# A change to a kernel

A Trainium2 kernel in raw Bass. Each change is traced through the code before it is run; then its result is given, and at the end why.

## The inputs

From the reference program:

~~~python
D_MODEL = 1024
BATCH = 1
SEQ = 1024
DEPTH = 1
DEC_BATCH = 8
DEC_SEQ = 16
PAST_LEN = 1024
CHUNK = 64
HEAD_DIM = 64
WINDOW = 128
WIN_CHUNKS = WINDOW // CHUNK
WIN_ROWS = WIN_CHUNKS * CHUNK
BAND = (WIN_CHUNKS + 1) * CHUNK
A_HEADS = 8
A_KV_HEADS = 2
A_GROUP = A_HEADS // A_KV_HEADS
A_WIDTH = A_HEADS * HEAD_DIM
A_KV_COLS = A_KV_HEADS * HEAD_DIM
B_HEADS = 4
B_V_DIM = 2 * HEAD_DIM
B_WIDTH = B_HEADS * B_V_DIM
B_QK_COLS = B_HEADS * 2 * HEAD_DIM
MIX_WIDTH = A_WIDTH + B_WIDTH
PLE_DIM = 256
Q_BLOCK = 128
NORM_EPS = 1e-6
SUBLN_EPS = 1e-5
NEG_INF = -1e30
IN_SIZES = (A_WIDTH, A_KV_COLS, A_KV_COLS, A_WIDTH, B_QK_COLS, B_QK_COLS, B_WIDTH, B_WIDTH)
IN_COLS = sum(IN_SIZES)
SPLIT_AT = tuple(int(c) for c in np.cumsum(IN_SIZES)[:-1])
kernel_name = 'hymba_swa_sink_diffattn_alibi_streaming_step'
_drawn_inputs = setup_inputs
def setup_inputs(seed: int = 0) -> dict:
    key = jax.random.key(seed)
    ks = jax.random.split(key, 24)
    f = jnp.float32
    n = lambda k, shape, s=1.0: (jax.random.normal(k, shape, f) * s).astype(f)
    return {
        'x_prompt': n(ks[0], (BATCH, SEQ, D_MODEL)),
        'x_sample': n(ks[1], (DEC_BATCH, DEC_SEQ, D_MODEL)),
        'cache_a_k': n(ks[2], (DEPTH, DEC_BATCH, WIN_ROWS, A_KV_HEADS, HEAD_DIM)),
        'cache_a_v': n(ks[3], (DEPTH, DEC_BATCH, WIN_ROWS, A_KV_HEADS, HEAD_DIM)),
        'cache_b_k': n(ks[4], (DEPTH, DEC_BATCH, PAST_LEN, B_HEADS, 2 * HEAD_DIM)),
        'cache_b_v': n(ks[5], (DEPTH, DEC_BATCH, PAST_LEN, B_HEADS, B_V_DIM)),
        'p_prompt': n(ks[6], (DEPTH, BATCH, SEQ, PLE_DIM)),
        'p_sample': n(ks[7], (DEPTH, DEC_BATCH, DEC_SEQ, PLE_DIM)),
        'pre_norm_g': 1.0 + n(ks[8], (DEPTH, D_MODEL), 0.05),
        'post_norm_g': 1.0 + n(ks[9], (DEPTH, D_MODEL), 0.05),
        'w_in': n(ks[10], (DEPTH, D_MODEL, IN_COLS), D_MODEL ** -0.5),
        'a_sinks': n(ks[11], (DEPTH, A_HEADS), 0.5),
        'b_lambda_q1': n(ks[12], (DEPTH, HEAD_DIM), 0.1),
        'b_lambda_k1': n(ks[13], (DEPTH, HEAD_DIM), 0.1),
        'b_lambda_q2': n(ks[14], (DEPTH, HEAD_DIM), 0.1),
        'b_lambda_k2': n(ks[15], (DEPTH, HEAD_DIM), 0.1),
        'b_subln_g': 1.0 + n(ks[16], (DEPTH, B_V_DIM), 0.05),
        'w_out': n(ks[17], (DEPTH, MIX_WIDTH, D_MODEL), MIX_WIDTH ** -0.5),
        'w_gate': n(ks[18], (DEPTH, D_MODEL, D_MODEL), D_MODEL ** -0.5),
        'w_ple': n(ks[19], (DEPTH, PLE_DIM, D_MODEL), PLE_DIM ** -0.5),
        'ple_norm_g': 1.0 + n(ks[20], (DEPTH, D_MODEL), 0.05),
    }
def setup_inputs(seed=0):
    import zlib
    import numpy as np
    out = dict(_drawn_inputs(seed))
    spreads = {}
    factors = {'a_sinks': 5.123, 'b_lambda_q2': 8.0, 'ple_norm_g': 3.191}
    for name, (base, spread) in spreads.items():
        noise = np.random.default_rng([zlib.crc32(name.encode()), seed]).standard_normal(out[name].shape)
        drawn = base * np.exp(spread * noise) if base else spread * noise
        out[name] = __import__('jax').numpy.asarray(drawn.astype(out[name].dtype))
    for name, factor in factors.items():
        out[name] = (out[name] * factor).astype(out[name].dtype)
    return out
~~~

## The kernel

This version passes the check below. Parts that the changes do not touch are left out, as marked.

~~~python
from contextlib import ExitStack
import numpy as np
import concourse.bass as bass
from concourse import mybir
F32 = mybir.dt.float32
F32R = mybir.dt.float32r
ALU = mybir.AluOpType
ACT = mybir.ActivationFunctionType
AX_X = mybir.AxisListType.X
P = 128
D = 1024
KT = D // P
SEQ = 1024
NT = SEQ // P
DEC = 8
DSEQ = 16
TOK = SEQ + DEC * DSEQ
TT = TOK // P
NCH = 3
RUN = TOK // NCH
PAST = 1024
CHUNK = 64
NCHUNK = SEQ // CHUNK
BAND = 3 * CHUNK
WIN = 2 * CHUNK
HD = 64
AG = 4
BH = 4
PLE = 256
PKT = PLE // P
ROWS = 5 * P
LAMBDA_INIT = 0.2
EPS = 1e-6
SUB_EPS = 1e-5
# ... lines 35 to 41 left out
G_KV = NZ // 2
G_Q = G_KV + NKV
G_IN = NB_IN // 2
def wait(eng, sem, value):
    if not isinstance(value, int) or value > 0:
        eng.wait_ge(sem, value)
def pipeline(eng, lags, pieces, period):
    most, end = max(lags), pieces[-1][0]
    def tick(group, newest, piece=None):
        for i, lag in enumerate(lags):
            at = newest - lag
            g = group + at // period
            if isinstance(g, int):
                steps = next((s for last, s in pieces if g < last), None) if g >= 0 else None
            else:
                steps = piece
            if steps and steps[i]:
                steps[i](g, at % period)
    first = 0
    for last, steps in pieces:
        start = min(first - (-(most + 2) // period), last)
        if last - start == 1:
            start = last
        for g in range(first, start):
            for r in range(period):
                tick(g, r)
        if start < last:
            with eng.Fori(start, last) as g:
                for r in range(period):
                    tick(g, r, steps)
        first = last
    for extra in range(most):
        tick(end, extra)
def stages(eng, last, period, steps):
    pipeline(eng, [lag for lag, _ in steps], [(last, [step for _, step in steps])], period)
def encoder_step(nc, xT, pT, w_in, w_out, w_gate, w_ple, gains, lam_in, sinks, tables,
# ... lines 78 to 80 left out
    with ExitStack() as whole:
        qo = whole.enter_context(nc.sbuf_tensor("qo", [P, 8, TOK], F32))
        consts = whole.enter_context(nc.sbuf_tensor("consts", [P, 2 * P], F32))
        ident = consts[:, 0:P]
        ones = consts[:, P:2 * P]
        gain = whole.enter_context(nc.sbuf_tensor("gain", [P, gains.shape[1]], F32))
        g_pre, g_post, g_ple, g_sub = gain[:, 0:8], gain[:, 8:16], gain[:, 16:24], gain[:, 24:25]
        with ExitStack() as attention:
            kT = attention.enter_context(nc.sbuf_tensor("kT", [P, 5, TOK], F32))
            v_tok = attention.enter_context(nc.sbuf_tensor("v_tok", [P, TT, ROWS], F32))
# ... lines 91 to 98 stand in the diff
    def __init__(self, nc, ctx, phase):
        self.nc, self.ctx, self.phase = nc, ctx, phase
    def sb(self, name, shape, dtype=F32):
        return self.ctx.enter_context(self.nc.sbuf_tensor(f"{self.phase}_{name}", shape, dtype))
    def ps(self, name, shape):
        return self.ctx.enter_context(self.nc.psum_tensor(f"{self.phase}_{name}", shape, F32))
    def sem(self, name):
        return self.ctx.enter_context(self.nc.semaphore(f"{self.phase}_{name}"))
class Rsqrt:
    STEPS = 5
    def __init__(self, mk, name, rows, cols, width, eps, places=None):
        if places is None:
            places = [mk.sb(f"{name}_{what}", [rows, cols])[:] for what in ("mean", "root", "guess", "rstd")]
        self.v, self.s, self.y, self.out = places
        self.by_dve = mk.sem(name + "_dve")
        self.by_act = mk.sem(name + "_act")
        self.width, self.eps = width, eps
    def mean(self, dve, total):
        dve.tensor_scalar(self.v, total, 1.0 / self.width, self.eps, ALU.mult, ALU.add).then_inc(self.by_dve, 1)
    def scalar(self, act, before=0):
        act.wait_ge(self.by_dve, self.STEPS * before + 1)
        act.activation(self.s, self.v, ACT.Sqrt).then_inc(self.by_act, 1)
    def invert(self, dve, before=0):
        done = self.STEPS * before
        dve.wait_ge(self.by_act, before + 1)
        dve.reciprocal(self.y, self.s).then_inc(self.by_dve, 1)
        dve.wait_ge(self.by_dve, done + 2)
        dve.scalar_tensor_tensor(out=self.s, in0=self.y, scalar=-0.5, in1=self.y,
                                 op0=ALU.mult, op1=ALU.mult).then_inc(self.by_dve, 1)
        dve.wait_ge(self.by_dve, done + 3)
        dve.tensor_tensor(self.v, self.s, self.v, ALU.mult).then_inc(self.by_dve, 1)
        dve.wait_ge(self.by_dve, done + 4)
        dve.scalar_tensor_tensor(out=self.out, in0=self.v, scalar=1.5, in1=self.y,
                                 op0=ALU.add, op1=ALU.mult).then_inc(self.by_dve, 1)
        dve.wait_ge(self.by_dve, done + 5)
    def vector(self, dve, total, before=0):
        self.mean(dve, total)
        self.invert(dve, before)
def three_passes(pe, out, w_hi, w_lo, x_hi, x_lo, start, stop):
    pe.matmul(out, w_hi, x_hi, start=start, stop=False)
    pe.matmul(out, w_hi, x_lo, start=False, stop=False)
    return pe.matmul(out, w_lo, x_hi, start=False, stop=stop)
def run(x, n):
    return x[:, n * RUN:(n + 1) * RUN]
def by_runs(x):
    return x.rearrange("p (n c) -> p n c", n=NCH)
def project(nc, xT, w_in, gains, tables, z_dram, vnew_dram, kT_out, vT_out,
            ka_cache, va_cache, rolled_k, rolled_v, qo, kT, v_tok, consts, gain):
    ident, ones, g_pre = consts[:, 0:P], consts[:, P:2 * P], gain[:, 0:8]
    with ExitStack() as ctx:
        mk = Maker(nc, ctx, "in")
        x_hi, x_lo = mk.sb("x_hi", [P, KT, TOK], F32R), mk.sb("x_lo", [P, KT, TOK], F32R)
        w_raw = [mk.sb(f"w_raw{s}", [P, KT, P]) for s in range(2)]
        w_hi = [mk.sb(f"w_hi{s}", [P, KT, P], F32R) for s in range(2)]
        w_lo = [mk.sb(f"w_lo{s}", [P, KT, P], F32R) for s in range(2)]
        squares = [mk.sb(f"squares{s}", [P, TOK]) for s in range(2)]
# ... lines 155 to 160 stand in the diff
        acc = [mk.ps(f"acc{s}", [P, NCH, 512]) for s in range(2)]
        small = mk.ps("small", [P, 2, 512])
        consts_in, gain_in = mk.sem("consts_in"), mk.sem("gain_in")
        x_in = [mk.sem(f"x_in{k}") for k in range(KT)]
        w_in_sem = [mk.sem(f"w_in{s}") for s in range(2)]
# ... lines 166 to 172 stand in the diff
        sums, diag_done, spread, rms_done = mk.sem("sums"), mk.sem("diag"), mk.sem("spread"), mk.sem("rms_done")
        v_turned, v_copied = mk.sem("v_turned"), mk.sem("v_copied")
        sigmoid, silu = mk.sem("sigmoid"), mk.sem("silu")
        def acc_runs(r):
            return acc[r][:, :, 0:RUN]
# ... lines 178 to 190 stand in the diff
            stages(sp, G_IN, 2, [(0, load)])
            sp.dma_start(rolled_k, ka_cache[:, :, DSEQ:WIN]).then_inc(rolled, 16)
            sp.dma_start(rolled_v, va_cache[:, DSEQ:WIN, :]).then_inc(rolled, 16)
            sp.wait_ge(v_copied, NKV * 3)
            sp.dma_start(vnew_dram, v_tok[:, TT - 1, :]).then_inc(vnew_stored, 16)
# ... lines 196 to 200 left out
        def _(act):
            def high(g, r):
                act.wait_ge(w_in_sem[r], 16 * (g + 1))
                wait(act, product, 2 * g + r - 1)
                act.activation(w_hi[r][:], w_raw[r][:], ACT.Copy).then_inc(w_hi_done, 1)
# ... lines 206 to 223 stand in the diff
                if r == 0:
                    return
                for j, (t0, n) in enumerate(((0, 4), (4, 4), (8, 1))):
                    act.wait_ge(v_turned, 3 * (g - G_KV) + j + 1)
                    act.activation(v_tok[:, t0:t0 + n, bass.ds((g - G_KV) * P, P)],
                                   small[:, j % 2, 0:n * P].rearrange("p (t c) -> p t c", t=n),
                                   ACT.Copy).then_inc(v_copied, 1)
            def store_kv(g, r):
                act.wait_ge(evacuated, 2 * g + r + 1)
                if r == 0:
                    act.dma_start(kT_out[g - G_KV], kT[:, g - G_KV, :]).then_inc(stored[0], 16)
                else:
                    act.dma_start(vT_out[g - G_KV], tmp[1][:]).then_inc(stored[1], 16)
            def gate(g, r):
                act.wait_ge(evacuated, 2 * g + r + 1)
                wait(act, stored[r], 16 * g)
                act.activation(squares[r][:], tmp[r][:], ACT.Sigmoid).then_inc(sigmoid, 1)
            def store_z(g, r):
                act.wait_ge(silu, 2 * g + r + 1)
                act.dma_start(z_dram[2 * g + r], squares[r][:]).then_inc(stored[r], 16)
            pipeline(act, (0, 2, 2), [(G_KV, (first_high, gate, store_z)), (G_Q, (high, copy_v, store_kv)),
# ... lines 245 to 251 stand in the diff
                                   ALU.subtract).then_inc(w_lo_done, 1)
            def swish(g, r):
                pool.wait_ge(sigmoid, 2 * g + r + 1)
                pool.tensor_tensor(squares[r][:], tmp[r][:], squares[r][:], ALU.mult).then_inc(silu, 1)
            pipeline(pool, (0, 2), [(G_KV, (low, swish)), (G_IN, (low, None))], 2)
        @block.tensor
        def _(pe):
            def multiply(g, r):
                pe.wait_ge(w_lo_done, 2 * g + r + 1)
                wait(pe, evacuated, 2 * g + r - 1)
                for k in range(KT):
                    if isinstance(g, int) and g == 0:
# ... lines 264 to 279 stand in the diff
                                          start=True, stop=True).then_inc(spread, 1)
                    for n in range(NCH):
                        last = three_passes(pe, acc[r][:, n, 0:RUN], w_hi[r][:, k, :], w_lo[r][:, k, :],
                                            run(x_hi[:, k, :], n), run(x_lo[:, k, :], n),
                                            start=(k == 0), stop=(k == KT - 1))
                last.then_inc(product, 1)
            def turn_v(g, r):
# ... lines 287 to 289 left out
                for j, (t0, n) in enumerate(((0, 4), (4, 4), (8, 1))):
                    wait(pe, v_copied, 3 * (g - G_KV) + (0, -1, 1)[j])
                    for t in range(n):
                        last = pe.transpose(small[:, j % 2, t * P:(t + 1) * P],
                                            tmp[1][:, (t0 + t) * P:(t0 + t + 1) * P], ident)
                    last.then_inc(v_turned, 1)
# ... lines 296 to 302 stand in the diff
                                         in1=x_hi[:, k, :].bitcast(F32), op0=ALU.mult,
# ... lines 304 to 313 stand in the diff
                dve.tensor_scalar(diag[:, t * P:(t + 1) * P], ident, norm.out[:, t:t + 1], None,
                                  ALU.mult).then_inc(diag_done, 1)
            for n in range(NCH):
                dve.wait_ge(spread, n + 1)
                dve.tensor_copy(run(rms[:], n), small[:, n % 2, 0:RUN]).then_inc(rms_done, 1)
            dve.wait_ge(rms_done, NCH)
            def out_z(g, r):
                dve.wait_ge(product, 2 * g + r + 1)
                wait(dve, silu, 2 * g + r - 1)
                dve.tensor_tensor(by_runs(tmp[r][:]), acc_runs(r), by_runs(rms[:]), ALU.mult).then_inc(evacuated, 1)
            def out_kv(g, r):
                dve.wait_ge(product, 2 * g + r + 1)
                if r == 0:
                    to = kT[:, g - G_KV, :]
                else:
# ... lines 329 to 333 left out
                    to = tmp[1][:]
                dve.tensor_tensor(by_runs(to), acc_runs(r), by_runs(rms[:]), ALU.mult).then_inc(evacuated, 1)
            def out_q(g, r):
                dve.wait_ge(product, 2 * g + r + 1)
                dve.scalar_tensor_tensor(out=by_runs(qo[:, 2 * (g - G_Q) + r, :]), in0=acc_runs(r), scalar=SCALE,
                                         in1=by_runs(rms[:]), op0=ALU.mult, op1=ALU.mult).then_inc(evacuated, 1)
            pipeline(dve, (0,), [(G_KV, (out_z,)), (G_Q, (out_kv,)), (G_IN, (out_q,))], 2)
            dve.wait_ge(evacuated, NB_IN)
class Ahead:
    def __init__(self, nc, ctx, lam_in, sinks, tables, kb_cache, vb_cache, ka_cache, va_cache, vnew_dram):
        mk = Maker(nc, ctx, "ahead")
        self.strip = mk.sb("strip", [P, SEQ])
        self.band = mk.sb("band", [P, AG, BAND])
        self.sink = mk.sb("sink", [P, AG + 1])
# ... lines 348 to 354 stand in the diff
        self.kb, self.vb = [mk.sb("kb0", [P, BH, PAST])], [mk.sb("vb0", [P, PAST // P, BH * P])]
        self.neg_lam, self.load_lambda, self.lambda_vector, self.lambda_scalar = neg_lambda(mk, lam_in)
# ... lines 357 to 376 left out
def neg_lambda(mk, lam_in):
# ... lines 378 to 383 left out
    def vector(dve):
        dve.wait_ge(arrived, 16)
        dve.tensor_tensor(prod[:], vec[:, 0:4:2, :], vec[:, 1:4:2, :], ALU.mult).then_inc(by_dve, 1)
        dve.wait_ge(by_dve, 1)
        dve.reduce_sum(dots[:], prod[:], axis=AX_X).then_inc(by_dve, 1)
        dve.wait_ge(by_act, 1)
        dve.tensor_scalar(exps[:, 0:1], exps[:, 0:1], LAMBDA_INIT, None, ALU.add).then_inc(by_dve, 1)
        dve.wait_ge(by_dve, 3)
        dve.tensor_tensor(out[:], exps[:, 1:2], exps[:, 0:1], ALU.subtract).then_inc(by_dve, 1)
        dve.wait_ge(by_dve, 4)
    def scalar(act):
# ... lines 395 to 408 stand in the diff
        inv = [mk.sb(f"inv{p}", [P, 2]) for p in range(4)]
# ... lines 410 to 428 stand in the diff
            return [(b, min(4, t + 1 - 4 * b)) for b in range(1 + (t >= 4))]
        block = ctx.enter_context(nc.Block())
        @block.sync
        def _(sp):
            ahead.load_tables(sp)
            ahead.load_keys(sp, 0, 0)
            ahead.load_values(sp, 0, 0)
        @block.gpsimd
        def _(pool):
            for p in range(2):
                for m in range(2):
                    pool.memset(slot[p][m][:], 0.0).then_inc(padded, 1)
# ... lines 441 to 448 left out
        def _(pe):
            def scores(h, t):
# ... lines 451 to 458 left out
            def turn(h, t):
                pe.wait_ge(weighted, 8 * h + t + 1)
                for b, n in banks(t):
                    count = PER_HEAD * h + banks_before[t] + b
                    wait(pe, block_out, count - 1)
                    side = (banks_before[t] + b) % 2
                    for j in range(n):
                        k = 4 * b + j
                        last = pe.transpose(blocks[:, side, j * P:(j + 1) * P],
                                            prob[t % 4][:, 0, k * P:(k + 1) * P], ident)
# ... lines 469 to 494 stand in the diff
                dve.tensor_scalar(nmax[t % 2][:, m:m + 1], top[t % 2][:, m:m + 1], -1.0, None,
                                  ALU.mult).then_inc(max_ready, 1)
            def bias(h, t):
                item = 8 * h + t
                if t == 0 and not (isinstance(h, int) and h == 0):
                    dve.wait_ge(biased, 2 * item)
                    dve.tensor_scalar(strip[:], strip[:], 0.25, None, ALU.mult).then_inc(stripped, 1)
                    dve.wait_ge(stripped, h)
                n = (t + 1) * P
                wait(dve, block_ready, PER_HEAD * h + (banks_before[t - 3] if t >= 3 else
                                                       banks_before[t + NT - 3] - PER_HEAD))
                dve.wait_ge(scored, 2 * item + 1)
                dve.memset(waited[:], 0.0)
                for m in range(2):
# ... lines 509 to 511 left out
                    dve.tensor_tensor_reduce(prob[t % 4][:, m, 0:n], score[m][:, 0:n], strip[:, SEQ - n:SEQ],
                                             1.0, LOWEST, ALU.add, ALU.max,
                                             top[t % 2][:, m:m + 1]).then_inc(biased, 1)
                negate(item, t, 1)
            def weigh(h, t):
                item = 8 * h + t
                dve.wait_ge(exp_done, 2 * item + 2)
                dve.reciprocal(inv[t % 4][:], norm[t % 2][:]).then_inc(inv_done, 1)
                dve.wait_ge(inv_done, item + 1)
                dve.scalar_tensor_tensor(out=coef[:], in0=inv[t % 4][:, 1:2], scalar=neg_lam[:, 0:1],
                                         in1=norm[t % 2][:, 0:1], op0=ALU.mult, op1=ALU.mult).then_inc(coef_done, 1)
                dve.wait_ge(coef_done, item + 1)
                n = (t + 1) * P
                dve.scalar_tensor_tensor(out=prob[t % 4][:, 0, 0:n], in0=prob[t % 4][:, 1, 0:n],
                                         scalar=coef[:, 0:1], in1=prob[t % 4][:, 0, 0:n],
# ... lines 527 to 548 stand in the diff
            def clear(h, t):
                wait(act, av_done, 8 * h + t - 1)
                for b, n in banks(t):
# ... lines 552 to 554 left out
                    act.activation(turned[t % 2][:, 4 * b:4 * b + n, :],
                                   blocks[:, side, 0:n * P].rearrange("p (k c) -> p k c", k=n),
                                   ACT.Copy).then_inc(block_out, 1)
            def exponent(h, t):
                item = 8 * h + t
                wait(act, weighted, item - 1)
                n = (t + 1) * P
                for m in range(2):
                    act.wait_ge(max_ready, 2 * item + m + 1)
# ... lines 564 to 590 stand in the diff
        nsink = mk.sb("nsink", [P, AG])
        slot = [mk.sb(f"slot{p}", [P, AG, P]) for p in range(2)]
        prob = [mk.sb(f"prob{p}", [P, AG, 2 * P]) for p in range(2)]
        turned = [mk.sb(f"turned{p}", [P, 2, AG * P]) for p in range(2)]
# ... lines 595 to 597 left out
        over = [mk.sb(f"over{p}", [P, AG]) for p in range(2)]
        sink_e = [mk.sb(f"sink_e{p}", [P, AG]) for p in range(2)]
        norm = [mk.sb(f"norm{p}", [P, AG]) for p in range(2)]
# ... lines 601 to 615 stand in the diff
            return CHUNK * r, BAND
        block = ctx.enter_context(nc.Block())
        @block.gpsimd
        def _(pool):
            for p in range(2):
                pool.memset(slot[p][:], 0.0).then_inc(padded, 1)
                pool.memset(prob[p][:], 0.0).then_inc(padded, 1)
            pool.wait_ge(padded, 4)
            def place(g, r):
                wait(pool, scored, 2 * g + r - 1)
                for m in range(2):
                    rows, cols = slice(m * HD, (m + 1) * HD), slice(m * CHUNK, (m + 1) * CHUNK)
                    pool.tensor_copy(slot[r][rows, :, cols],
                                     qo[rows, 0:AG, bass.ds((2 * g + r) * CHUNK, CHUNK)]).then_inc(q_ready, 1)
            stages(pool, NCHUNK // 2, 2, [(0, place)])
        @block.tensor
        def _(pe):
            def scores(g, r):
# ... lines 634 to 642 stand in the diff
                item = 2 * g + r
                pe.wait_ge(exp_done, (AG + 1) * (item + 1))
                first = 1 if isinstance(g, int) and g == 0 else 0
                for b in range(first, 2):
                    wait(pe, (out_act, out_dve)[b], item)
                    for h in range(AG):
                        last = pe.transpose(blocks[:, b, h * P:(h + 1) * P],
                                            prob[r][:, h, b * P:(b + 1) * P], ident)
                last.then_inc(block_ready, 1)
            def average(g, r):
# ... lines 653 to 655 left out
                wait(pe, o_done, item)
                first = 1 if isinstance(g, int) and g == 0 else 0
                for h in range(AG):
                    for b in range(first, 2):
                        last = pe.matmul(mixed[:, h * P:(h + 1) * P], turned[r][:, b, h * P:(h + 1) * P],
                                         v_tok[:, g - 1 + b, 0:P], start=(b == first), stop=(b == 1))
                last.then_inc(av_done, 1)
            def turn_o(g, r):
                item = 2 * g + r
                pe.wait_ge(o_done, item + 1)
                wait(pe, o_out, 2 * item)
# ... lines 667 to 679 stand in the diff
                dve.wait_ge(scored, item + 1)
                wait(dve, block_ready, item - 1)
# ... lines 682 to 688 stand in the diff
                dve.scalar_tensor_tensor(out=nmax[r][:], in0=top[r][:], scalar=-1.0, in1=nsink[:],
                                         op0=ALU.mult, op1=ALU.min).then_inc(max_ready, 1)
                dve.wait_ge(max_ready, item + 1)
                dve.tensor_tensor(over[r][:], nmax[r][:], nsink[:], ALU.subtract).then_inc(over_done, 1)
            def total(g, r):
                item = 2 * g + r
                dve.wait_ge(exp_done, (AG + 1) * (item + 1))
                dve.tensor_tensor(den[r][:], norm[r][:], sink_e[r][:], ALU.add).then_inc(den_done, 1)
                dve.wait_ge(den_done, item + 1)
                dve.reciprocal(inv[r][:], den[r][:]).then_inc(inv_done, 1)
            def clear(g, r):
                item = 2 * g + r
                dve.wait_ge(block_ready, item + 1)
                dve.tensor_copy(turned[r][:, 1, :], blocks[:, 1, :]).then_inc(out_dve, 1)
            def take(g, r):
                item = 2 * g + r
                dve.wait_ge(av_done, item + 1)
# ... lines 706 to 712 stand in the diff
                item = 2 * g + r
                col, n = seen(g, r)
                act.wait_ge(over_done, item + 1)
                for h in range(AG):
                    act.activation(prob[r][:, h, col:col + n], prob[r][:, h, col:col + n], ACT.Exp,
                                   bias=nmax[r][:, h:h + 1], accum_out=norm[r][:, h:h + 1]).then_inc(exp_done, 1)
                act.activation(sink_e[r][:], over[r][:], ACT.Exp).then_inc(exp_done, 1)
            def clear(g, r):
                item = 2 * g + r
                act.wait_ge(block_ready, item + 1)
                if isinstance(g, int) and g == 0:
                    act.nop().then_inc(out_act, 1)
                else:
                    act.activation(turned[r][:, 0, :], blocks[:, 0, :], ACT.Copy).then_inc(out_act, 1)
            def store_o(g, r):
                item = 2 * g + r
                act.wait_ge(o_turned, item + 1)
                for m in range(2):
                    rows = slice(m * HD, (m + 1) * HD)
# ... lines 732 to 738 stand in the diff
        mk = Maker(nc, ctx, "smp")
        ahead.kb.append(mk.sb("kb1", [P, BH, PAST]))
        ahead.vb.append(mk.sb("vb1", [P, PAST // P, BH * P]))
        kb, vb, ka, va, vn = ahead.kb, ahead.vb, ahead.ka, ahead.va, ahead.vn
        nsink = mk.sb("nsink", [P, 1])
        row_coef = mk.sb("row_coef", [P, 1])
        slot_b = [mk.sb(f"slot_b{p}", [P, BH * P]) for p in range(2)]
# ... lines 746 to 748 left out
        turned = mk.sb("turned", [P, 11, P])
# ... lines 750 to 752 left out
        top, nmax, inv = mk.sb("top", [P, 2]), mk.sb("nmax", [P, 2]), mk.sb("inv", [P, 2])
        over, coef, den = mk.sb("over", [P, 1]), mk.sb("coef", [P, 1]), mk.sb("den", [P, 2])
        norm = mk.sb("norm", [P, 3])
        score = mk.ps("score", [P, 3, 512])
# ... lines 757 to 763 left out
        biased, max_ready, over_done = mk.sem("biased"), mk.sem("max_ready"), mk.sem("over_done")
# ... lines 765 to 767 left out
        av_done, o_done, posted = mk.sem("av_done"), mk.sem("o_done"), mk.sem("posted")
# ... lines 769 to 783 left out
        def _(pool):
# ... lines 785 to 788 left out
            def place(g, r):
# ... lines 790 to 792 left out
                for m in range(2):
                    rows = slice(m * HD, (m + 1) * HD)
                    to = slot_b[r][rows, :].rearrange("p (h x) -> p h x", x=P)
# ... lines 796 to 809 left out
        def _(pe):
            def scores(g, r):
# ... lines 812 to 825 left out
            def turn(g, r):
# ... lines 827 to 842 left out
            def average(g, r):
# ... lines 844 to 857 left out
        def _(dve):
# ... lines 859 to 863 left out
            def bias(g, r):
# ... lines 865 to 890 left out
            def clear(g, r):
# ... lines 892 to 897 left out
            def take(g, r):
# ... lines 899 to 906 left out
        def _(act):
            def exponent(g, r):
# ... lines 909 to 915 left out
            def clear(g, r):
# ... lines 917 to 938 left out
def merge(nc, xT, pT, w_out, w_gate, w_ple, z_dram, yT, qo, ident, ones, g_sub, g_post, g_ple):
    NB = 8
    PLE0, GATE0, END = NB, 2 * NB, 3 * NB
    with ExitStack() as ctx:
        mk = Maker(nc, ctx, "mrg")
# ... lines 944 to 947 left out
        w_raw = [mk.sb(f"w_raw{s}", [P, KT, P]) for s in range(2)]
        w_hi = [mk.sb(f"w_hi{s}", [P, KT, P], F32R) for s in range(2)]
        w_lo = [mk.sb(f"w_lo{s}", [P, KT, P], F32R) for s in range(2)]
        work = [mk.sb(f"work{s}", [P, TOK]) for s in range(2)]
        total = mk.sb("total", [P, TOK])
        rms = mk.sb("rms", [P, TOK])
        gain_sub = mk.sb("gain_sub", [P, 1])
# ... lines 955 to 965 left out
        x_in, p_in, y_out = mk.sem("x_in"), mk.sem("p_in"), mk.sem("y_out")
        sub_squared, sub_summed, sub_scaled = mk.sem("sub_squared"), mk.sem("sub_summed"), mk.sem("sub_scaled")
        gain_done, gated, a_hi_done, a_lo_done = mk.sem("gain_done"), mk.sem("gated"), mk.sem("a_hi_done"), mk.sem("a_lo_done")
        w_hi_done, w_lo_done = mk.sem("w_hi_done"), mk.sem("w_lo_done")
        product = mk.sem("product")
        mix_out, ple_out = mk.sem("mix_out"), mk.sem("ple_out")
        squared, added = mk.sem("squared"), mk.sem("added")
        sums, diag_done, spread, rms_done = mk.sem("sums"), mk.sem("diag"), mk.sem("spread"), mk.sem("rms_done")
        normed, h_done, h_hi_done, h_lo_done = mk.sem("normed"), mk.sem("h_done"), mk.sem("h_hi"), mk.sem("h_lo")
# ... lines 975 to 1017 left out
        def _(act):
            def high(j):
                act.wait_ge(w_in[j % 2], 16 * loads_of_slot(j))
                if j >= 2:
                    act.wait_ge(product, j - 1 if j < PLE0 or j >= GATE0 + 2 else NB)
                act.activation(w_hi[j % 2][:], w_raw[j % 2][:], ACT.Copy).then_inc(w_hi_done, 1)
            def square(j, counted):
                if counted + j >= 2:
                    act.wait_ge(added, counted + max(j - 1, 2) if j >= 2 else counted)
                act.activation(work[j % 2][:], mix[:, j, :], ACT.Square).then_inc(squared, 1)
# ... lines 1028 to 1137 left out
        def _(dve):
# ... lines 1139 to 1157 left out
            def add(j, counted):
# ... lines 1159 to 1223 left out
def kernel(**inputs):
# ... lines 1225 to 1236 left out
    gains = np.concatenate([f[k][0].reshape(KT, P).T for k in ("pre_norm_g", "post_norm_g", "ple_norm_g")]
# ... lines 1238 to 1242 left out
        xT=_feature_major(x_all), pT=_feature_major(p_all),
# ... lines 1244 to 1246 left out
        gains=gains, lam_in=np.broadcast_to(lam, (P, 4, HD)), sinks=sinks,
# ... lines 1248 to 1276 left out
~~~

## The check

Each version is built for the chip and then run in the instruction-level simulator with its race detector on. The run must end, and the outputs must be finite and agree with the reference within bounds. A version can fail by a data race, a semaphore race, a deadlock, NaN or inf, wrong values, a read of memory that it has not written, or a refusal by the build. The simulator fills memory that was never written with NaN and refuses most reads of bytes that still belong to an earlier tile.

## Change 1, to the kernel above

~~~diff
--- before.py
+++ after.py
@@ -91,8 +91,10 @@
             project(nc, xT, w_in, gains, tables, z_dram, vnew_dram, kT_out, vT_out,
                     ka_cache, va_cache, rolled_k, rolled_v, qo, kT, v_tok, consts, gain)
             ahead = Ahead(nc, attention, lam_in, sinks, tables, kb_cache, vb_cache, ka_cache, va_cache, vnew_dram)
-            diff_prompt(nc, ahead, qo, kT, v_tok, ident, g_sub)
-            window_prompt(nc, ahead, qo, kT, v_tok, ident)
+            with ExitStack() as prompt:
+                diff_o = prompt.enter_context(nc.sbuf_tensor("diff_o", [P, BH * NT, P], F32))
+                diff_prompt(nc, ahead, diff_o, qo, kT, v_tok, ident)
+                window_prompt(nc, ahead, diff_o, qo, kT, v_tok, ident, g_sub)
             sample(nc, ahead, z_dram, qo, kT, ident)
         merge(nc, xT, pT, w_out, w_gate, w_ple, z_dram, yT, qo, ident, ones, g_sub, g_post, g_ple)
 class Maker:
@@ -155,6 +157,7 @@
         rms = mk.sb("rms", [P, TOK])
         tmp = [mk.sb(f"tmp{s}", [P, TOK]) for s in range(2)]
         total = tmp[1]
+        half = rms
         diag = total
         norm = Rsqrt(mk, "norm", P, TT, D, EPS)
         x_raw = qo
@@ -166,7 +169,7 @@
         stored = [mk.sem(f"stored{s}") for s in range(2)]
         vnew_stored, rolled = mk.sem("vnew_stored"), mk.sem("rolled")
         x_hi_done, x_lo_done = mk.sem("x_hi_done"), mk.sem("x_lo_done")
-        squared, added = mk.sem("squared"), mk.sem("added")
+        squared, added, half_steps = mk.sem("squared"), mk.sem("added"), mk.sem("half_steps")
         w_hi_done, w_lo_done = mk.sem("w_hi_done"), mk.sem("w_lo_done")
         product = mk.sem("product")
         evacuated = mk.sem("evacuated")
@@ -178,13 +181,13 @@
         block = ctx.enter_context(nc.Block())
         @block.sync
         def _(sp):
-            sp.dma_start(gain[:], gains).then_inc(gain_in, 16)
-            sp.dma_start(x_raw[:, 0, :], xT[:, 0, :]).then_inc(x_in[0], 16)
             def load(g, r):
                 wait(sp, w_lo_done, 2 * g + r - 1)
                 sp.dma_start(w_raw[r][:], w_in[2 * g + r]).then_inc(w_in_sem[r], 16)
                 if isinstance(g, int) and g == 0:
-                    for k in range(1 + 3 * r, 4 + 4 * r):
+                    if r == 0:
+                        sp.dma_start(gain[:], gains).then_inc(gain_in, 16)
+                    for k in range(5 * r, 5 + 3 * r):
                         sp.dma_start(x_raw[:, k, :], xT[:, k, :]).then_inc(x_in[k], 16)
                     if r == 0:
                         sp.dma_start(consts[:], tables["consts"]).then_inc(consts_in, 16)
@@ -206,18 +209,19 @@
             def first_high(g, r):
                 if g > 0:
                     return high(g, r)
-                for k in range(4 * r, 4 * r + 4):
+                if r == 0:
+                    high(0, 0)
+                for k in range(5 * r, 5 + 3 * r):
                     act.wait_ge(x_in[k], 16)
                     if k == 0:
                         act.wait_ge(gain_in, 16)
                     act.activation(x_hi[:, k, :], x_raw[:, k, :], ACT.Copy,
                                    scale=g_pre[:, k:k + 1]).then_inc(x_hi_done, 1)
-                    if k % 4 == 3 * r:
-                        high(0, r)
                 if r == 1:
-                    for k in range(KT):
-                        if k >= 2:
-                            act.wait_ge(added, max(2, k - 1))
+                    high(0, 1)
+                    for k in range(KT // 2, KT):
+                        if k >= KT // 2 + 2:
+                            act.wait_ge(added, max(2, k - KT // 2 - 1))
                         act.activation(squares[k % 2][:], x_raw[:, k, :], ACT.Square).then_inc(squared, 1)
                     norm.scalar(act)
             def copy_v(g, r):
@@ -245,7 +249,17 @@
                                       (G_IN, (high, None, None))], 2)
         @block.gpsimd
         def _(pool):
+            for k in range(KT // 2):
+                pool.wait_ge(x_in[k], 16)
+                to = half if k == 0 else tmp[0]
+                pool.tensor_tensor(to[:], x_raw[:, k, :], x_raw[:, k, :], ALU.mult).then_inc(half_steps, 1)
+                if k >= 1:
+                    pool.wait_ge(half_steps, 2 * k)
+                    pool.tensor_tensor(half[:], half[:], tmp[0][:], ALU.add).then_inc(half_steps, 1)
+                    pool.wait_ge(half_steps, 2 * k + 1)
             def low(g, r):
+                if isinstance(g, int) and g == r == 0:
+                    return
                 pool.wait_ge(w_hi_done, 2 * g + r + 1)
                 wait(pool, product, 2 * g + r - 1)
                 pool.tensor_tensor(w_lo[r][:], w_raw[r][:], w_hi[r][:].bitcast(F32),
@@ -264,16 +278,16 @@
                         if r == 0:
                             pe.wait_ge(x_hi_done, k + 1)
                             pe.wait_ge(x_lo_done, k + 1)
-                        elif k == 5:
-                            pe.wait_ge(added, KT)
+                        elif k == 4:
+                            pe.wait_ge(added, KT // 2 + 1)
                             pe.wait_ge(consts_in, 16)
                             for t in range(TT):
                                 last = pe.matmul(small[:, 0, t:t + 1], total[:, t * P:(t + 1) * P], ones[:, 0:1],
                                                  start=True, stop=True)
                             last.then_inc(sums, 1)
                         elif k == KT - 1:
-                            pe.wait_ge(diag_done, TT)
                             for n in range(NCH):
+                                pe.wait_ge(diag_done, TT // NCH * (n + 1))
                                 if n == 2:
                                     pe.wait_ge(rms_done, 1)
                                 pe.matmul(small[:, n % 2, 0:RUN], ones, run(diag[:], n),
@@ -296,7 +310,8 @@
             pipeline(pe, (0, 1), [(G_KV, (multiply, None)), (G_Q, (multiply, turn_v)), (G_IN, (multiply, None))], 2)
         @block.vector
         def _(dve):
-            dve.wait_ge(gain_in, 16)
+            dve.wait_ge(w_hi_done, 1)
+            dve.tensor_tensor(w_lo[0][:], w_raw[0][:], w_hi[0][:].bitcast(F32), ALU.subtract).then_inc(w_lo_done, 1)
             for k in range(KT):
                 dve.wait_ge(x_hi_done, k + 1)
                 dve.scalar_tensor_tensor(out=x_lo[:, k, :], in0=x_raw[:, k, :], scalar=g_pre[:, k:k + 1],
@@ -304,10 +319,13 @@
                                          op1=ALU.subtract).then_inc(x_lo_done, 1)
             dve.wait_ge(squared, 2)
             dve.tensor_tensor(total[:], squares[0][:], squares[1][:], ALU.add).then_inc(added, 2)
-            for k in range(2, KT):
+            for k in range(2, KT // 2):
                 dve.wait_ge(squared, k + 1)
                 dve.wait_ge(added, k)
                 dve.tensor_tensor(total[:], total[:], squares[k % 2][:], ALU.add).then_inc(added, 1)
+            dve.wait_ge(added, KT // 2)
+            dve.wait_ge(half_steps, KT - 1)
+            dve.tensor_tensor(total[:], total[:], half[:], ALU.add).then_inc(added, 1)
             dve.wait_ge(sums, 1)
             norm.vector(dve, small[:, 0, 0:TT])
             for t in range(TT):
@@ -348,7 +366,6 @@
         self.bias_b, self.bias_a = mk.sb("bias_b", [P, PAST + DSEQ]), mk.sb("bias_a", [P, WIN + DSEQ])
         self.pick = mk.sb("pick", [P, P])
         self.is_map = mk.sb("is_map", [P, 2])
-        self.gain_sub = mk.sb("gain_sub", [P, 1])
         self.ka = [mk.sb(f"ka{p}", [P, WIN]) for p in range(2)]
         self.va = [mk.sb(f"va{p}", [P, P]) for p in range(2)]
         self.vn = [mk.sb(f"vn{p}", [DSEQ, ROWS]) for p in range(2)]
@@ -395,14 +412,12 @@
         act.wait_ge(by_dve, 2)
         act.activation(exps[:], dots[:], ACT.Exp).then_inc(by_act, 1)
     return out, load, vector, scalar
-def diff_prompt(nc, ahead, qo, kT, v_tok, ident, g_sub):
+def diff_prompt(nc, ahead, o, qo, kT, v_tok, ident):
     with ExitStack() as ctx:
         mk = Maker(nc, ctx, "diff")
         slot = [[mk.sb(f"slot{p}{m}", [P, P]) for m in range(2)] for p in range(2)]
         prob = [mk.sb(f"prob{p}", [P, 2, SEQ]) for p in range(4)]
         turned = [mk.sb(f"turned{p}", [P, NT, P]) for p in range(2)]
-        o = mk.sb("o", [P, BH * NT, P])
-        o_head = mk.sb("o_head", [P, NT, P])
         nmax = [mk.sb(f"nmax{p}", [P, 2]) for p in range(2)]
         top = [mk.sb(f"top{p}", [P, 2]) for p in range(2)]
         norm = [mk.sb(f"norm{p}", [P, 2]) for p in range(2)]
@@ -410,19 +425,14 @@
         coef = mk.sb("coef", [P, 1])
         waited = mk.sb("waited", [P, 1])
         neg_lam, strip = ahead.neg_lam, ahead.strip
-        ssq = mk.sb("ssq", [P, NT])
-        sub = Rsqrt(mk, "sub", P, NT, P, SUB_EPS)
         score = [mk.ps(f"score{m}", [P, SEQ]) for m in range(2)]
         blocks = mk.ps("blocks", [P, 2, 512])
-        mixed = mk.ps("mixed", [P, 512])
-        o_turn = mk.ps("o_turn", [P, 512])
+        mixed = [mk.ps(f"mixed{p}", [P, 512]) for p in range(2)]
         padded, q_ready, scored, biased = mk.sem("padded"), mk.sem("q_ready"), mk.sem("scored"), mk.sem("biased")
         max_ready, exp_done, inv_done = mk.sem("max_ready"), mk.sem("exp_done"), mk.sem("inv_done")
         coef_done, weighted = mk.sem("coef_done"), mk.sem("weighted")
         block_ready, block_out = mk.sem("block_ready"), mk.sem("block_out")
         av_done, o_done, stripped = mk.sem("av_done"), mk.sem("o_done"), mk.sem("stripped")
-        o_squared, ssq_done, scaled = mk.sem("o_squared"), mk.sem("ssq_done"), mk.sem("scaled")
-        o_turned, o_out, gain_done = mk.sem("o_turned"), mk.sem("o_out"), mk.sem("gain_done")
         banks_before = [sum(1 + (u >= 4) for u in range(t)) for t in range(NT + 1)]
         PER_HEAD = banks_before[NT]
         def banks(t):
@@ -469,26 +479,15 @@
                     last.then_inc(block_ready, 1)
             def average(h, t):
                 pe.wait_ge(block_out, PER_HEAD * h + banks_before[t + 1])
-                wait(pe, o_done, 8 * h + t)
+                wait(pe, o_done, 8 * h + t - 1)
                 for k in range(t + 1):
-                    last = pe.matmul(mixed[:, 0:P], turned[t % 2][:, k, :], v_tok[:, k, bass.ds((h + 1) * P, P)],
+                    last = pe.matmul(mixed[t % 2][:, 0:P], turned[t % 2][:, k, :], v_tok[:, k, bass.ds((h + 1) * P, P)],
                                      start=(k == 0), stop=(k == t))
                 last.then_inc(av_done, 1)
-            def turn_o(j):
-                def step(h, t):
-                    if t < NT - 1:
-                        return
-                    pe.wait_ge(scaled, h + 1)
-                    wait(pe, o_out, 2 * h + j)
-                    for i in range(4):
-                        last = pe.transpose(o_turn[:, i * P:(i + 1) * P], o_head[:, 4 * j + i, :], ident)
-                    last.then_inc(o_turned, 1)
-                return step
-            stages(pe, BH, NT, [(0, scores), (2, turn), (3, average), (6, turn_o(0)), (6, turn_o(1))])
+            stages(pe, BH, NT, [(0, scores), (2, turn), (3, average)])
         @block.vector
         def _(dve):
             ahead.lambda_vector(dve)
-            dve.tensor_scalar(ahead.gain_sub[:], g_sub, 1.0 - LAMBDA_INIT, None, ALU.mult).then_inc(gain_done, 1)
             dve.wait_ge(ahead.strip_in, 16)
             def negate(item, t, m):
                 dve.wait_ge(biased, 2 * item + m + 1)
@@ -527,22 +526,9 @@
                                          op0=ALU.mult, op1=ALU.add).then_inc(weighted, 1)
             def take(h, t):
                 dve.wait_ge(av_done, 8 * h + t + 1)
-                dve.tensor_scalar(o[:, 8 * h + t, :], mixed[:, 0:P], inv[t % 4][:, 0:1], None,
+                dve.tensor_scalar(o[:, 8 * h + t, :], mixed[t % 2][:, 0:P], inv[t % 4][:, 0:1], None,
                                   ALU.mult).then_inc(o_done, 1)
-            def mean_square(h, t):
-                if t < NT - 1:
-                    return
-                dve.wait_ge(o_squared, h + 1)
-                dve.reduce_sum(ssq[:], o_head[:], axis=AX_X).then_inc(ssq_done, 1)
-                dve.wait_ge(ssq_done, h + 1)
-                sub.mean(dve, ssq[:])
-            def normalise(h, t):
-                if t < NT - 1:
-                    return
-                sub.invert(dve, h)
-                dve.tensor_tensor(o_head[:], o[:, bass.ds(8 * h, 8), :], sub.out[:, :, None].to_broadcast([P, NT, P]),
-                                  ALU.mult).then_inc(scaled, 1)
-            stages(dve, BH, NT, [(4, take), (0, bias), (1, weigh), (5, mean_square), (6, normalise)])
+            stages(dve, BH, NT, [(4, take), (0, bias), (1, weigh)])
         @block.scalar
         def _(act):
             ahead.lambda_scalar(act)
@@ -564,27 +550,9 @@
                     act.activation(prob[t % 4][:, m, 0:n], prob[t % 4][:, m, 0:n], ACT.Exp,
                                    bias=nmax[t % 2][:, m:m + 1],
                                    accum_out=norm[t % 2][:, m:m + 1]).then_inc(exp_done, 1)
-            def square(h, t):
-                if t < NT - 1:
-                    return
-                act.wait_ge(o_done, 8 * h + 8)
-                wait(act, o_turned, 2 * h)
-                act.activation(o_head[:], o[:, bass.ds(8 * h, 8), :], ACT.Square).then_inc(o_squared, 1)
-            def root(h, t):
-                if t == NT - 1:
-                    sub.scalar(act, h)
-            def store_o(h, t):
-                if t < NT - 1:
-                    return
-                if isinstance(h, int) and h == 0:
-                    act.wait_ge(gain_done, 1)
-                for j in range(2):
-                    act.wait_ge(o_turned, 2 * h + j + 1)
-                    act.activation(qo[:, BH + h, 512 * j:512 * j + 512], o_turn[:],
-                                   ACT.Copy, scale=ahead.gain_sub[:]).then_inc(o_out, 1)
-            stages(act, BH, NT, [(0, exponent), (2, clear), (4, square), (5, root), (6, store_o)])
-            act.wait_ge(o_out, 2 * BH)
-def window_prompt(nc, ahead, qo, kT, v_tok, ident):
+            stages(act, BH, NT, [(0, exponent), (2, clear)])
+def window_prompt(nc, ahead, diff_o, qo, kT, v_tok, ident, g_sub):
+    NORM = NCHUNK // 4
     with ExitStack() as ctx:
         mk = Maker(nc, ctx, "win")
         bias_tab = ahead.band
@@ -601,15 +569,23 @@
         den = [mk.sb(f"den{p}", [P, AG]) for p in range(2)]
         inv = [mk.sb(f"inv{p}", [P, AG]) for p in range(2)]
         waited = mk.sb("waited", [P, 1])
-        score = [mk.ps(f"score{p}", [P, 2, 512]) for p in range(2)]
+        squares = mk.sb("squares", [P, 4, P])
+        normed = mk.sb("normed", [P, 4, P])
+        ssq = mk.sb("ssq", [P, BH * NT])
+        sub = Rsqrt(mk, "sub", P, BH * NT, P, SUB_EPS)
+        gain_sub = mk.sb("gain_sub", [P, 1])
+        score = mk.ps("score", [P, 2, 512])
         blocks = mk.ps("blocks", [P, 2, 512])
         mixed = mk.ps("mixed", [P, 512])
         o_turn = mk.ps("o_turn", [P, 512])
+        d_turn = mk.ps("d_turn", [P, 512])
         padded, nsink_done, q_ready, scored = mk.sem("padded"), mk.sem("nsink_done"), mk.sem("q_ready"), mk.sem("scored")
         biased, max_ready, over_done = mk.sem("biased"), mk.sem("max_ready"), mk.sem("over_done")
         exp_done, den_done, inv_done = mk.sem("exp_done"), mk.sem("den_done"), mk.sem("inv_done")
         block_ready, out_act, out_dve = mk.sem("block_ready"), mk.sem("out_act"), mk.sem("out_dve")
         av_done, o_done, o_turned, o_out = mk.sem("av_done"), mk.sem("o_done"), mk.sem("o_turned"), mk.sem("o_out")
+        d_squared, d_summed, d_scaled = mk.sem("d_squared"), mk.sem("d_summed"), mk.sem("d_scaled")
+        d_turned, d_out, gain_done = mk.sem("d_turned"), mk.sem("d_out"), mk.sem("gain_done")
         def seen(g, r):
             if isinstance(g, int) and g == 0:
                 return P, CHUNK * (r + 1)
@@ -634,9 +610,9 @@
                 item = 2 * g + r
                 _, n = seen(g, r)
                 pe.wait_ge(q_ready, 2 * item + 2)
-                wait(pe, biased, AG * (item - 1))
+                wait(pe, biased, AG * item)
                 for h in range(AG):
-                    last = pe.matmul(score[r][:, h // 2, (h % 2) * 256:(h % 2) * 256 + n], slot[r][:, h, :],
+                    last = pe.matmul(score[:, h // 2, (h % 2) * 256:(h % 2) * 256 + n], slot[r][:, h, :],
                                      kT[:, 0, bass.ds((item + 1) * CHUNK - n, n)], start=True, stop=True)
                 last.then_inc(scored, 1)
             def turn(g, r):
@@ -667,13 +643,22 @@
                 for h in range(AG):
                     last = pe.transpose(o_turn[:, h * P:(h + 1) * P], o[r][:, h, :], ident)
                 last.then_inc(o_turned, 1)
-            stages(pe, NCHUNK // 2, 2, [(0, scores), (1, turn), (2, average), (3, turn_o)])
+            def turn_diff(g, r):
+                j = 2 * (g - NORM) + r
+                pe.wait_ge(d_scaled, j + 1)
+                wait(pe, d_out, j)
+                for i in range(4):
+                    last = pe.transpose(d_turn[:, i * P:(i + 1) * P], normed[:, i, :], ident)
+                last.then_inc(d_turned, 1)
+            pipeline(pe, (0, 1, 2, 3, 1), [(NORM, (scores, turn, average, turn_o, None)),
+                                           (2 * NORM, (scores, turn, average, turn_o, turn_diff))], 2)
         @block.vector
         def _(dve):
             dve.wait_ge(ahead.band_in, 32)
             dve.wait_ge(padded, 4)
             dve.tensor_scalar(nsink[:], ahead.sink[:, 0:AG], -1.0, None, ALU.mult).then_inc(nsink_done, 1)
             dve.wait_ge(nsink_done, 1)
+            dve.tensor_scalar(gain_sub[:], g_sub, 1.0 - LAMBDA_INIT, None, ALU.mult).then_inc(gain_done, 1)
             def bias(g, r):
                 item = 2 * g + r
                 col, n = seen(g, r)
@@ -682,7 +667,7 @@
                 dve.memset(waited[:], 0.0)
                 for h in range(AG):
                     dve.tensor_tensor_reduce(prob[r][:, h, col:col + n],
-                                             score[r][:, h // 2, (h % 2) * 256:(h % 2) * 256 + n],
+                                             score[:, h // 2, (h % 2) * 256:(h % 2) * 256 + n],
                                              bias_tab[:, h, BAND - n:BAND], 1.0, LOWEST, ALU.add, ALU.max,
                                              top[r][:, h:h + 1]).then_inc(biased, 1)
                 dve.wait_ge(biased, AG * (item + 1))
@@ -706,7 +691,21 @@
                 wait(dve, o_turned, item - 1)
                 dve.tensor_tensor(o[r][:], mixed[:].rearrange("p (h c) -> p h c", h=AG),
                                   inv[r][:, :, None].to_broadcast([P, AG, P]), ALU.mult).then_inc(o_done, 1)
-            stages(dve, NCHUNK // 2, 2, [(3, take), (0, bias), (1, total), (1, clear)])
+            def sum_diff(g, r):
+                j = 2 * g + r
+                dve.wait_ge(d_squared, j + 1)
+                dve.reduce_sum(ssq[:, bass.ds(4 * j, 4)], squares[:], axis=AX_X).then_inc(d_summed, 1)
+            def scale_diff(g, r):
+                j = 2 * (g - NORM) + r
+                if isinstance(g, int) and j == 0:
+                    dve.wait_ge(d_summed, 2 * NORM)
+                    sub.vector(dve, ssq[:])
+                wait(dve, d_turned, j)
+                dve.tensor_tensor(normed[:], diff_o[:, bass.ds(4 * j, 4), :],
+                                  sub.out[:, bass.ds(4 * j, 4), None].to_broadcast([P, 4, P]),
+                                  ALU.mult).then_inc(d_scaled, 1)
+            pipeline(dve, (3, 0, 1, 1, 1, 1), [(NORM, (take, bias, total, clear, sum_diff, None)),
+                                               (2 * NORM, (take, bias, total, clear, None, scale_diff))], 2)
         @block.scalar
         def _(act):
             def exponent(g, r):
@@ -732,7 +731,25 @@
                     act.activation(qo[rows, 0:AG, bass.ds(item * CHUNK, CHUNK)],
                                    o_turn[:].rearrange("p (h c) -> p h c", h=AG)[rows, :, m * CHUNK:(m + 1) * CHUNK],
                                    ACT.Copy).then_inc(o_out, 1)
-            stages(act, NCHUNK // 2, 2, [(1, clear), (0, exponent), (3, store_o)])
+            def square_diff(g, r):
+                j = 2 * g + r
+                wait(act, d_summed, j)
+                act.activation(squares[:], diff_o[:, bass.ds(4 * j, 4), :], ACT.Square).then_inc(d_squared, 1)
+            def store_diff(g, r):
+                j = 2 * (g - NORM) + r
+                if isinstance(g, int) and j == 0:
+                    act.wait_ge(gain_done, 1)
+                act.wait_ge(d_turned, j + 1)
+                act.activation(qo[:, BH + g - NORM, 512 * r:512 * r + 512], d_turn[:], ACT.Copy,
+                               scale=gain_sub[:]).then_inc(d_out, 1)
+            def root_diff(g, r):
+                if isinstance(g, int) and g == NORM and r == 0:
+                    sub.scalar(act)
+            pipeline(act, (1, 0, 3, 0, 1, 1), [
+                (NORM, (clear, exponent, store_o, square_diff, None, None)),
+                (2 * NORM, (clear, exponent, store_o, None, root_diff, store_diff))], 2)
+            act.wait_ge(o_out, 2 * NCHUNK)
+            act.wait_ge(d_out, 2 * NORM)
 def sample(nc, ahead, z_dram, qo, kT, ident):
     ROW = 2 * DSEQ
     with ExitStack() as ctx:
~~~

### Trace

Step 1. The hunks, in order.
- Lines 91: new `diff_o` [P, 32, P], held over both prompt phases; `g_sub` moves to the window phase.
- 157 and 169: `half = rms`, new `half_steps`.
- 181: SP loads w first, then gain, x 0..4, consts; x 5..7 in the r=1 load.
- 206: ACT does `high(0, 0)` first, then x_hi 0..4, x_hi 5..7, `high(0, 1)`, and squares only k=4..7.
- 245: Pool squares and sums k=0..3 into `half` through `tmp[0]`, and `low` skips (0,0).
- 264: PE takes the sums at k=4 and waits on `diag_done` per run.
- 296 and 304: DVE makes `w_lo[0]` with `w_lo_done`, and adds `half` into `total`.
- 348 to 564: the diff phase loses norm, transpose and store, and `mixed` becomes two banks.
- 601 to 732: the window phase gets one `score`, plus `squares`, `normed`, `ssq`, `d_turn` and six steps for the diff output.

Step 2. Pool's partial sum. k=0 raises `half_steps` to 1. k=1: multiply 2, wait 2, add 3, wait 3. k=2: 4, 5. k=3: 6, 7. DVE waits `half_steps, KT - 1` = 7, the last add. `tmp[0]` is rewritten only after the wait for the previous add. Each x_raw k is read after `x_in[k]` 16. `half` is rms, which DVE overwrites only after `spread`; that follows `diag_done` and hence `added` 5, so its read is over. DVE's `out_z(0,0)` writes `tmp[0]` later on the engine that waited for 7. All operands are SBUF F32, legal for Pool.

Step 3. `added`: 2, then k=2 and 3 give 3 and 4, and the half add gives 5. PE waits `KT // 2 + 1` = 5. ACT's squares k=4 and 5 fill both slots; k=6 and 7 each wait for `added` 2, when both slots have been read. DVE takes slot 0 at `squared` 3 and slot 1 at 4. Four plus four terms are present.

Step 4. Diag runs. RUN is 384, three blocks of 128; the PE waits are 3, 6, 9. Run n reads diag blocks 3n..3n+2, already written. Bank 0 of `small` is rewritten by n=0 after DVE read the sums, since diag follows the norm. n=2 waits `rms_done` 1. This holds.

Step 5. DVE lost `wait_ge(gain_in, 16)` yet reads g_pre. It first waits `x_hi_done` 1, and ACT raised that after its own `gain_in` wait at k=0. The order is carried over.

Step 6. `w_lo_done`. Who raises it now? DVE: `dve.wait_ge(w_hi_done, 1)`, then `tensor_tensor(w_lo[0]...).then_inc(w_lo_done, 1)`. Pool: after the half sums, low(0,1) runs `wait_ge(w_hi_done, 2)`; `product` 0 is no wait; then subtract and `then_inc(w_lo_done, 1)`. Does anything put DVE's increment before Pool's? Pool's waits up to there are `x_in[0..3]`, its own `half_steps` and `w_hi_done` 2. The last comes from ACT's `high(0, 1)`, which waits `w_in_sem[1]` 16 and no `product`. Before it ACT waits `w_in_sem[0]`, `x_in[k]` and `gain_in`. SP's load(0,1) has `w_lo_done` 0, no wait. So no chain leads from DVE's subtraction to Pool's increment.

Step 7. Consumers. PE multiply(0,0) does `pe.wait_ge(w_lo_done, 1)` and then reads `w_lo[0]`. SP load(1,0) waits `w_lo_done` 2*1+0-1 = 1 and then overwrites `w_raw[0]`, which DVE's subtraction reads. Either increment meets value 1. If Pool's came first, PE would read an unfinished `w_lo[0]` and the DMA could overwrite `w_raw[0]` early. PE's later `x_lo_done` wait does follow the DVE subtraction in queue order, but SP has no such second wait. By likely timing DVE is first by microseconds, as Pool has seven passes over 1152 columns, but the Trainium skill's overview page says the engines run in parallel and synchronise only through semaphores. Before the change Pool alone raised it, so value 1 named one instruction. This is a wait that different increments can meet.

Step 8. Diff phase. Item i uses `mixed[i % 2]`; PE waits `o_done` i-1, the take of i-2. PSUM: score 4 banks, blocks 2, mixed 2, total 8. `inv[t % 4]`: take(N-4) precedes weigh(N-1), which reuses the slot of N-5. Sound. The last `o_done` waited for is 30, so the takes of items 30 and 31 reach the next phase through the Block end alone. Are they read early? ACT's square j=7 reads items 28..31, after `d_summed` 7 raised by DVE far behind those takes in a FIFO queue. How the Block end drains is not printed; this stays a small doubt.

Step 9. Window pipeline. NORM 4, most lag 3: start = 3, and 4-3 = 1 makes it 4; the second piece likewise becomes 8. On PE, DVE and ACT everything is unrolled, so `g` is an int. PSUM: 2+2+1+1+1 = 7 banks. scores(item) waits `biased` 4*item, the full read of the single `score`; for item 1 that is 4.

Step 10. Squares and sums: j=0..7, ACT waits `d_summed` j, DVE waits `d_squared` j+1. DVE sum(3,1) is in tick (4,0) and scale(4,0) in tick (4,1), where it waits `d_summed` 8 and then for ACT's root. ACT in tick (4,1) first needs `block_ready` 9, `over_done` 10 and `o_turned` 7. DVE's take and bias come before scale in that tick, and PE's turn_diff is last, so the root is reached. No cycle.

Step 11. Scale j writes `normed` after `d_turned` j; PE waits `d_scaled` j+1 and `d_out` j; ACT waits `d_turned` j+1. Middle trip j=3 (g=5, r=1): items 12..15, head 1, tokens 512..1023, stored at `qo[:, 5, 512:1024]`. Last j=7 gives items 28..31, head 3. `gain_sub` is covered by `gain_done` and lies per partition on the feature axis, as after the transpose. `by_dve` and `by_act` run once, with `before` 0. The B heads of qo have no other reader in this phase. `diff_o` is 16 KiB, in place of `o` of the same size, and the 4 KiB `o_head` is gone, so space is no concern in the diff phase.

Step 12. Weighing. Arithmetic and counts agree, and the simulated timing would give right numbers. The fault is on every build: `w_lo_done` is raised by DVE and by Pool with no order between them, while PE and SP wait for value 1. The forecast is a semaphore race in the project phase; the data race on `w_raw[0]` is the same fault seen from the other side. A detector that follows only the order actually taken could let it through.

Verdict before the run: it fails with a semaphore race (chance of passing: 20 in 100).

### Result

The version failed with a semaphore race.

~~~text
SemaphoreRace: Pool (I-363) increments semaphore 124:in_w_lo_done from 1 to 2 and is not ordered after SP (I-7768)'s wait for it >= 1, which can be met by DVE (I-1909) (incremented it to 1) and also by this update: on hardware the wait may pass after either.
~~~

## Trying a fix

Steps 6 and 7 found this fault. Semaphore 124 is `w_lo_done`: DVE (I-1909) raises it to 1 for `w_lo[0]`, Pool (I-363) from 1 to 2 for `w_lo[1]`, and SP's I-7768 is the wait in `load(1, 0)`. Pool must wait for DVE's increment first.

~~~diff
--- before.py
+++ after.py
@@ -260,4 +260,5 @@
             def low(g, r):
                 if isinstance(g, int) and g == r == 0:
+                    pool.wait_ge(w_lo_done, 1)
                     return
                 pool.wait_ge(w_hi_done, 2 * g + r + 1)
~~~

Every Pool increment of `w_lo_done` now comes after DVE's, the one increment that a wait for 1 counts, so PE and SP can meet 1 only by `w_lo[0]`. Totals stay the same. DVE's subtraction needs only `w_hi_done` 1, which ACT raises without Pool, so the new wait closes no cycle. The remaining risk is a fault in the diff or window phase that this early message hid; none is visible in the printed lines. Chance of passing: 84 in 100.

The patched version passed the check.

The patched version passed in the simulator; it was not run on a chip. The run confirms that Pool's new wait removes the reported race and closes no cycle, and it shows no second fault behind it. The patch cures the fault by ordering Pool's first increment after DVE's. It gives up only the overlap of Pool's subtraction for `w_lo[1]` with DVE's for `w_lo[0]`.

## Why change 1 failed

The rule that decides the case is the checker's: an increment that a wait did not count, but that could meet it in place of a counted one, must be ordered after that wait, or else after the increments that the wait counted. The message names the missing order after SP's wait, and step 6 shows that no chain led from DVE's increment either. Before the change Pool alone raised the semaphore, in queue order, so its second increment always came after its first.

On a chip, the overview page orders engines by semaphores only, so an early pass would let the DMA overwrite `w_raw[0]` under DVE's read. Pool's seven passes over `[P, TOK]` make that order improbable. Whether a chip ever takes it is not run.

The trace in hindsight. The forecast before the first run was right, and steps 6 and 7 decided it: step 6 found the missing chain, and step 7 worked out SP's threshold of 1. One clause of step 7 is false: that PE "would read an unfinished `w_lo[0]`". Before its first matmul `multiply(0,0)` also waits for `x_lo_done` 1, which DVE raises after its subtraction in its in-order queue, as the same step goes on to say; only SP's reload of `w_raw[0]` is exposed. The result settles step 12's doubt that a detector "could let it through": the checker reports the pair although DVE incremented first. The patched version adds only Pool's wait, so step 8's small doubt about the takes of items 30 and 31 raises no complaint in the simulator. PE's wait at 1, which step 7 also names, is not in the message.

To carry over. When one item of a counted semaphore's work moves to another engine, check each wait on that semaphore: an increment of either engine that the wait does not count, but that could meet it in place of a counted one, must be ordered after that wait or after the increments that it counts. If it is ordered after neither, a wait at the first value can be met by either engine.
